# Two-block decoder forward pass: mLSTM, causal attention, and convolutional gated feed-forward layers

A Trainium2 kernel in Tile, and a series of changes to it. Each change is traced through the code, then its result is given.

The kernel carries 256 tokens through an mLSTM block, a gated feed-forward layer with a short convolution, a causal attention block and a second such layer, with the residual stream kept transposed in `hT`. Projection weights arrive by DMA in `wraw`, and `unit` splits them into `F32R` high and low parts, so that TensorE forms each product from three partial products that accumulate in PSUM. ScalarE and VectorE evacuate the sums, and with GpSimd they apply norms, gates and softmax, and split the results for the next projection. TensorE runs in program order, and `mix` places small side tasks between the matmuls of a large projection. The pools `const`, `keep`, `wraw`, `wsp` and `work` stay open throughout, each phase adds two pools of its own, and slot releases and tracked dependencies order the engines.

## The inputs

The reference program's inputs, by name, type and shape:

~~~text
x: float32 [1, 256, 1024]
a_norm: float32 [1, 1024]
a_w_in: float32 [1, 1024, 3080]
a_b_gates: float32 [1, 2, 4]
a_h_norm: float32 [1, 1024]
a_w_out: float32 [1, 1024, 1024]
kv_norm: float32 [1024]
w_kv: float32 [1024, 2048]
k_norm: float32 [128]
b_norm: float32 [1, 1024]
b_w_q: float32 [1, 1024, 1024]
b_q_norm: float32 [1, 128]
b_w_o: float32 [1, 1024, 1024]
f_norm: float32 [2, 1024]
f_w_up: float32 [2, 1024, 5632]
f_conv_w: float32 [2, 3, 5632]
f_conv_b: float32 [2, 5632]
f_w_down: float32 [2, 2816, 1024]
~~~

## The kernel

This version passes the check below.

~~~python
import math
from contextlib import ExitStack
import numpy as np
import concourse.bass as bass
import concourse.tile as tile
from concourse import mybir
from concourse._compat import with_exitstack
from concourse.masks import make_identity
F32 = mybir.dt.float32
F32R = mybir.dt.float32r
BF16 = mybir.dt.bfloat16
AF = mybir.ActivationFunctionType
OP = mybir.AluOpType
AX = mybir.AxisListType
P = 128
D = 1024
S = 256
KD = D // P
NT = S // P
FF = 2816
KF = FF // P
MH = 4
MQ = 128
MV = 256
AH = 8
DH = 128
ROT = 32
HALF = 16
EPS = 1e-6
BIG = 1e30
L = 2
DEFER = 3
AHEAD = 2
GROUP = 4
HOLD = 4
WARM = 8
WHOLE = 6
PIECES = 2
C_KVNORM, C_BNORM, C_FNORM, C_HN = 0, 8, 16, 32
C_KG, C_QG = 40, 41
C_CW = 42
C_CB = C_CW + L * 3 * 2 * KF
N_PAR = C_CB + L * 2 * KF
C_WG, C_ANORM = 0, KD * 2 * MH
N_FIRST = C_ANORM + KD
R_G, R_KG, R_QG = 0, 2 * MH, 2 * MH + ROT
N_ROW = 2 * MH + 2 * ROT
class Once:
    def __init__(self, make):
        self.make, self.made = make, None
    def __call__(self):
        if self.made is None:
            self.made = self.make()
        return self.made
def mix(steps, items=()):
    items, now = list(items), 0.0
    for cost, step in steps:
        while items and items[0][0] <= now:
            items.pop(0)[1]()
        step()
        now += cost
    for _, item in items:
        item()
@with_exitstack
def yoco_kernel(ctx: ExitStack, tc: tile.TileContext, A, out):
    nc = tc.nc
    ctx.enter_context(tc.manual_schedule(engines={mybir.EngineType.PE}))
    const = ctx.enter_context(tc.tile_pool(name="const", bufs=1))
    keep = ctx.enter_context(tc.tile_pool(name="keep", bufs=1))
    wraw = ctx.enter_context(tc.tile_pool(name="wraw", bufs=3))
    wsp = ctx.enter_context(tc.tile_pool(name="wsp", bufs=4))
    work = ctx.enter_context(tc.tile_pool(name="work", bufs=2))
    pacc = ctx.enter_context(tc.tile_pool(name="pacc", bufs=5, space=bass.MemoryType.PSUM))
    pmis = ctx.enter_context(tc.tile_pool(name="pmis", bufs=3, space=bass.MemoryType.PSUM))
    hT = keep.tile([P, KD, S], F32, name="hT")
    fst = const.tile([P, N_FIRST], F32, name="fst")
    par = const.tile([P, N_PAR], F32, name="par")
    row = const.tile([P, N_ROW], F32, name="row")
    rope = const.tile([P, NT, 2, ROT], F32, name="rope")
    raw0 = wraw.tile([P, 2048], F32, name="raw")
    nc.sync.dma_start(hT[:, 0], A["xT"][:, 0])
    nc.sync.dma_start(fst, A["first"])
    nc.sync.dma_start(hT[:, 1], A["xT"][:, 1])
    for j in range(4):
        c = slice(j * 512, (j + 1) * 512)
        nc.sync.dma_start(raw0[:, c], A["w_kq"][0, :, c])
        if j < 3:
            k = slice(2 * j + 2, 2 * j + 4)
            nc.sync.dma_start(hT[:, k], A["xT"][:, k])
    raw1 = wraw.tile([P, 2048], F32, name="raw")
    for j in range(2):
        c = slice(j * 1024, (j + 1) * 1024)
        nc.sync.dma_start(raw1[:, c], A["w_kq"][1, :, c])
        if j == 0:
            nc.sync.dma_start(row, A["row"].to_broadcast([P, N_ROW]))
    wgs = wsp.tile([P, 2048], F32R, name="hi")[:, :KD * P]
    mhalf = const.tile([P, 8], F32, name="mhalf")
    nc.gpsimd.memset(mhalf, -0.5)
    nc.scalar.activation(const.tile([P, 1], F32, name="tables"), mhalf[:, :1], AF.Exp)
    warm = const.tile([P, 512], BF16, name="warm")
    nc.vector.memset(warm, 0.0)
    for j in range(WARM):
        ps = pmis.tile([P, 512], F32, name="mis")
        nc.tensor.matmul(ps, warm[:, :P], warm, start=True, stop=True)
    nc.gpsimd.memset(wgs.bitcast(F32), 0.0)
    ident = const.tile([P, P], F32, name="ident")
    make_identity(nc, ident)
    both8 = const.tile([P, 2 * MH], F32, name="both8")
    nc.gpsimd.tensor_tensor(out=both8, in0=ident[:, :2 * MH], in1=ident[:, 2 * MH:4 * MH], op=OP.add)
    sel = const.tile([P, MH, P], F32, name="sel")
    nc.gpsimd.memset(sel, 0.0)
    nc.gpsimd.affine_select(out=sel, in_=sel, pattern=[[-1, MH], [0, P]],
                            compare_op=OP.not_equal, fill=1.0, base=0, channel_multiplier=1)
    tri = const.tile([P, S], F32, name="tri")
    nc.gpsimd.memset(tri, 1.0)
    nc.gpsimd.affine_select(out=tri[:, :P], in_=tri[:, :P], pattern=[[1, P]],
                            compare_op=OP.is_ge, fill=0.0, base=0, channel_multiplier=-1)
    cmask = const.tile([P, S], F32, name="cmask")
    nc.gpsimd.memset(cmask, 0.0)
    nc.gpsimd.affine_select(out=cmask[:, :P], in_=cmask[:, :P], pattern=[[1, P]],
                            compare_op=OP.is_ge, fill=BIG, base=0, channel_multiplier=-1)
    identb = const.tile([P, P], BF16, name="identb")
    nc.gpsimd.tensor_copy(identb, ident)
    amaskf = const.tile([P, S], F32, name="amaskf")
    nc.gpsimd.memset(amaskf, 0.0)
    nc.gpsimd.affine_select(out=amaskf[:, P:], in_=amaskf[:, P:], pattern=[[-1, P]],
                            compare_op=OP.is_ge, fill=-BIG, base=0, channel_multiplier=1)
    amask = const.tile([P, S], BF16, name="amask")
    nc.gpsimd.tensor_copy(amask, amaskf)
    def unit(src, length, raw=None, pieces=PIECES):
        if raw is None:
            raw = wraw.tile([P, 2048], F32, name="raw")[:, :length]
            nc.sync.dma_start(raw, src)
        hi = wsp.tile([P, 2048], F32R, name="hi")[:, :length]
        lo = wsp.tile([P, 2048], F32R, name="lo")[:, :length]
        for j in range(pieces):
            c = slice(j * length // pieces, (j + 1) * length // pieces)
            nc.scalar.activation(hi[:, c], raw[:, c], AF.Copy)
            nc.vector.tensor_tensor(lo[:, c], raw[:, c], hi[:, c].bitcast(F32), OP.subtract)
        return hi, lo
    def split(hi, lo, src, g=None):
        if g is None:
            nc.scalar.activation(hi, src, AF.Copy)
            nc.vector.tensor_tensor(lo, src, hi.bitcast(F32), OP.subtract)
        else:
            nc.scalar.activation(hi, src, AF.Copy, scale=g)
            nc.vector.scalar_tensor_tensor(lo, src, g, hi.bitcast(F32), op0=OP.mult, op1=OP.subtract)
    def operand(pool, name, n):
        ts = [pool.tile([P, 2 * S], F32R, name=f"{name}{k}") for k in range(n)]
        return [t[:, :S] for t in ts], [t[:, S:] for t in ts], ts
    setA = operand(keep, "xa", KD)
    setB = operand(keep, "xb", KD)
    sqacc = keep.tile([P, S], F32, name="sqacc")
    def squares(k, eng):
        if k == 0:
            nc.scalar.activation(sqacc, hT[:, k], AF.Square)
        else:
            sq = work.tile([P, S], F32, name="sq")
            nc.scalar.activation(sq, hT[:, k], AF.Square)
            eng.tensor_tensor(out=sqacc, in0=sqacc, in1=sq, op=OP.add)
    def feed(k, gains):
        for col, (xh, xl, _) in gains:
            split(xh[k], xl[k], hT[:, k], par[:, col + k:col + k + 1])
        squares(k, nc.vector if k == KD - 1 else nc.gpsimd)
    class Rstd:
        def sums(self):
            ps = pmis.tile([P, 512], F32, name="mis")
            for t in range(NT):
                nc.tensor.matmul(ps[:, t:t + 1], sqacc[:, t * P:(t + 1) * P], tri[:, P:P + 1], start=True, stop=True)
            ms = work.tile([P, NT], F32, name="ms")
            nc.vector.tensor_scalar(ms, ps[:, :NT], 1.0 / D, EPS, op0=OP.mult, op1=OP.add)
            self.rc = work.tile([P, NT], F32, name="rc")
            nc.gpsimd.tensor_tensor(out=self.rc, in0=ms, in1=mhalf[:, :NT], op=OP.pow)
        def row(self):
            pb = pmis.tile([P, 512], F32, name="mis")
            for t in range(NT):
                nc.tensor.transpose(pb[:, t * P:(t + 1) * P], self.rc[:, t:t + 1].to_broadcast([P, P]), ident)
            self.rB = work.tile([P, S], F32, name="rB")
            nc.scalar.activation(self.rB, pb[:, :S], AF.Copy)
    def steps_w(ps, w, at, x, ks, kall, done=None, apart=True, alone=(True, True)):
        xh, xl, both = x
        def one(k):
            (hi, lo), p = w(), ps()
            c = slice(at(k), at(k) + P)
            last = k == kall - 1
            def high():
                if not apart:
                    for n, xs in enumerate((xh, xl)):
                        nc.tensor.matmul(p[:, :S], hi[:, c], xs[k], start=alone[0] and k == 0 and n == 0,
                                         stop=alone[1] and last and n == 1)
                    return
                nc.tensor.matmul(p, hi[:, c], both[k], start=k == 0, stop=last)
            if k == 0:
                high()
            nc.tensor.matmul(p[:, :S], lo[:, c], xh[k], start=False, stop=False)
            if k > 0:
                high()
            if last and done is not None:
                done(p)
        return [(0.32, lambda k=k: one(k)) for k in ks]
    def steps_x(t, units, x, done):
        xh, xl, _ = x
        ts = slice(t * P, (t + 1) * P)
        ps = Once(acc)
        def one(k):
            (hi, lo), p = units[k // 4](), ps()
            c = slice((k % 4) * 512, (k % 4 + 1) * 512)
            nc.tensor.matmul(p, xh[k][:, ts], hi[:, c], start=k == 0, stop=False)
            nc.tensor.matmul(p, xh[k][:, ts], lo[:, c], start=False, stop=False)
            nc.tensor.matmul(p, xl[k][:, ts], hi[:, c], start=False, stop=k == KD - 1)
            if k == KD - 1:
                done(t, p)
        return [(0.64, lambda k=k: one(k)) for k in range(KD)]
    def block_x(src, first, x, done):
        u = [Once(lambda j=j: unit(src[first + j], 2048)) for j in range(2)]
        return [s for t in range(NT) for s in steps_x(t, u, x, done)]
    def acc():
        return pacc.tile([P, 512], F32, name="acc")
    def whole(ps):
        y = work.tile([P, S], F32, name="whole", bufs=WHOLE)
        nc.scalar.activation(y, ps[:, S:], AF.Copy)
        nc.vector.tensor_tensor(y, ps[:, :S], y, OP.add)
        return y
    def mis():
        return pmis.tile([P, 512], F32, name="mis")
    def residual(n, ps, gains, apart=True):
        nc.vector.tensor_tensor(hT[:, n], ps[:, :S], hT[:, n], OP.add)
        if apart:
            nc.vector.tensor_tensor(hT[:, n], ps[:, S:], hT[:, n], OP.add)
        if gains is None:
            nc.sync.dma_start(out[:, n, :], hT[:, n])
        else:
            feed(n, gains)
    def project_out(src, x, gains, items):
        w = [Once(lambda u=u: unit(src[u], 2048)) for u in range(4)]
        ps = [Once(acc) for n in range(KD)]
        def st(n, ks):
            return steps_w(ps[n], w[n // 2], lambda k: k * 256 + (n % 2) * P, x, ks, KD,
                           lambda p: residual(n, p, gains, False), False)
        mix([s for n in range(GROUP) for s in st(n, range(KD // 2))], items)
        mix([s for n in range(GROUP) for s in st(n, range(KD // 2, KD))])
        for n in range(GROUP, KD):
            mix(st(n, range(KD)))
    def conv_ffn(l, gains):
        r = Rstd()
        with tc.tile_pool(name=f"ffn{l}", bufs=1, reuse_waits="tile") as fp, \
                tc.tile_pool(name=f"ffw{l}", bufs=2, reuse_waits="tile") as fw:
            act = operand(fp, "f", KF)
            ah, al, _ = act
            def conv(u, c):
                w = [par[:, C_CW + (l * 3 + j) * 2 * KF + c:][:, :1] for j in range(3)]
                b = par[:, C_CB + l * 2 * KF + c:][:, :1]
                y = fw.tile([P, S], F32, name="y", bufs=4)
                nc.scalar.activation(y, u, AF.Identity, bias=b, scale=w[2])
                for j in (1, 0):
                    d = 2 - j
                    nc.vector.scalar_tensor_tensor(y[:, d:], u[:, :S - d], w[j], y[:, d:],
                                                   op0=OP.mult, op1=OP.add)
                return y
            def finish(i, ps):
                if i < DEFER:
                    u = [work.tile([P, S], F32, name="whole", bufs=WHOLE) for half in range(2)]
                    for half in range(2):
                        nc.vector.tensor_tensor(u[half], ps()[:, half * S:(half + 1) * S], r.rB, OP.mult)
                else:
                    u = [whole(ps[half]()) for half in range(2)]
                y = [conv(u[half], half * KF + i) for half in range(2)]
                sg = fw.tile([P, S], F32, name="sg", bufs=2)
                nc.scalar.activation(sg, y[1], AF.Silu)
                a = fw.tile([P, S], F32, name="a", bufs=2)
                nc.gpsimd.tensor_tensor(out=a, in0=sg, in1=y[0], op=OP.mult)
                nc.scalar.activation(ah[i], a, AF.Copy)
                nc.gpsimd.tensor_tensor(out=al[i], in0=a, in1=ah[i].bitcast(F32), op=OP.subtract)
            def rescale():
                r.row()
                g0 = C_FNORM + l * KD
                for k in range(KD):
                    xs = fw.tile([P, S], F32, name="xs", bufs=4)
                    nc.vector.scalar_tensor_tensor(xs, hT[:, k], par[:, g0 + k:g0 + k + 1], r.rB,
                                                   op0=OP.mult, op1=OP.mult)
                    nc.scalar.activation(setB[0][k], xs, AF.Copy)
                    nc.gpsimd.tensor_tensor(out=setB[1][k], in0=xs, in1=setB[0][k].bitcast(F32), op=OP.subtract)
            def pair(i, ks):
                def place(half):
                    return ps[i][half] if i >= DEFER else lambda: ps[i]()[:, half * S:(half + 1) * S]
                return [s for half in range(2)
                        for s in steps_w(place(half), w[i], lambda k, half=half: k * 256 + half * P,
                                         setB if i >= DEFER else setA, ks, KD, apart=i >= DEFER,
                                         alone=(i >= DEFER or half == 0, i >= DEFER or half == 1))]
            w = [Once(lambda i=i: unit(A["w_up"][l, i], 2048)) for i in range(KF)]
            ps = [Once(acc) if i < DEFER else [Once(acc) for half in range(2)] for i in range(KF)]
            mix([s for k in range(KD) for i in range(AHEAD) for s in pair_k(pair, i, k)],
                [(4.4, r.sums), (6.0, rescale)])
            for i in range(AHEAD):
                finish(i, ps[i])
            for i in range(AHEAD, KF):
                mix(pair(i, range(KD)))
                finish(i, ps[i])
            wd = [Once(lambda i=i: unit(A["w_down"][l, i], 11 * P)) for i in range(2 * KD)]
            pd = [Once(acc) for n in range(KD)]
            def down(n, ks):
                apart = gains is not None or n < KD - 1
                return [s for k in ks for s in
                        steps_w(pd[n], wd[2 * n + k // 11], lambda q: (q % 11) * P, act, [k], KF,
                                lambda p: residual(n, p, gains, apart), apart)]
            for ks in (range(KF // 2), range(KF // 2, KF)):
                for n in range(HOLD):
                    mix(down(n, ks))
            for n in range(HOLD, KD):
                mix(down(n, range(KF)))
    def pair_k(pair, i, k):
        return pair(i, [k])
    wgv = wgs.rearrange("p (k m) -> p k m", k=KD)
    split(wgv[:, :, :2 * MH], wgv[:, :, 2 * MH:4 * MH],
          fst[:, :KD * 2 * MH].rearrange("p (k m) -> p k m", k=KD))
    for k in range(KD):
        split(setA[0][k], setA[1][k], hT[:, k], fst[:, C_ANORM + k:C_ANORM + k + 1])
    for k in range(KD):
        sq = work.tile([P, S], F32, name="sq") if k > 0 else sqacc
        nc.gpsimd.tensor_tensor(out=sq, in0=hT[:, k], in1=hT[:, k], op=OP.mult)
        if k > 0:
            nc.vector.tensor_tensor(sqacc, sqacc, sq, OP.add)
    with tc.tile_pool(name="mls", bufs=1, reuse_waits="tile") as mp, \
            tc.tile_pool(name="mlw", bufs=2, reuse_waits="tile") as mw:
        r = Rstd()
        psg = acc()
        grow = []
        lf = mp.tile([P, NT, MH], F32, name="lf")
        gs = mp.tile([P, NT, 2 * MH], F32, name="gs")
        fc = mp.tile([P, NT, MH], F32, name="fc")
        av = mp.tile([P, NT, MH], F32, name="av")
        em = mp.tile([P, NT, MH], F32, name="em")
        mxs = [mp.tile([P, P + S], F32, name="mx0"), mp.tile([MH, P + S], F32, name="mx1")]
        mx = [t[:MH] for t in mxs]
        nc.gpsimd.memset(mxs[0], 0.0)
        nc.gpsimd.memset(mx[1][:, :P], 0.0)
        mrow = mxs[0][:, P:]
        mh = mp.tile([P, S], F32R, name="mh")
        ml = mp.tile([P, S], F32R, name="ml")
        selr = mp.tile([P, MH, P], F32R, name="selr")
        for z in (mh, ml):
            nc.gpsimd.memset(z.bitcast(F32), 0.0)
        nc.scalar.activation(selr, sel, AF.Copy)
        E = [mp.tile([P, 384], F32, name=f"E{h}") for h in range(MH)]
        def gates():
            pt = mis()
            for t in range(NT):
                nc.tensor.matmul(pt[:, t * 2 * MH:(t + 1) * 2 * MH], grow[0][:, t * P:(t + 1) * P], both8,
                                 start=True, stop=True)
            for t in range(NT):
                nc.vector.scalar_tensor_tensor(gs[:, t], pt[:, t * 2 * MH:(t + 1) * 2 * MH], r.rc[:, t:t + 1],
                                               row[:, R_G:R_G + 2 * MH], op0=OP.mult, op1=OP.add)
            fg = gs[:, :, MH:]
            nc.vector.scalar_tensor_tensor(lf, fg, -1.0, fg, op0=OP.mult, op1=OP.min)
            nc.scalar.activation(lf, lf, AF.Exp)
            nc.scalar.activation(lf, lf, AF.Ln, bias=1.0)
            nc.vector.scalar_tensor_tensor(lf, fg, 0.0, lf, op0=OP.min, op1=OP.subtract)
        def sums_f():
            pf = mis()
            nc.tensor.matmul(pf[:, :MH], tri[:, :P], lf[:, 0], start=True, stop=True)
            nc.tensor.matmul(pf[:, MH:2 * MH], tri[:, P:], lf[:, 0], start=True, stop=False)
            nc.tensor.matmul(pf[:, MH:2 * MH], tri[:, :P], lf[:, 1], start=False, stop=True)
            nc.scalar.activation(fc.rearrange("p t h -> p (t h)"), pf[:, :NT * MH], AF.Copy)
            nc.gpsimd.tensor_tensor(out=av, in0=gs[:, :, :MH], in1=fc, op=OP.subtract)
        def maxima():
            pa = mis()
            for t in range(NT):
                nc.tensor.transpose(pa[:MH, t * P:(t + 1) * P], av[:, t], ident)
            nc.vector.tensor_scalar(mx[0][:, P:], pa[:MH, :S], 0.0, None, op0=OP.max)
            src = 0
            for step in range(8):
                d = 1 << step
                nc.vector.tensor_tensor(mx[1 - src][:, P:], mx[src][:, P:],
                                        mx[src][:, P - d:P + S - d], OP.max)
                src = 1 - src
            split(mh[:MH], ml[:MH], mrow[:MH])
        def floors():
            pc = mis()
            for t in range(NT):
                nc.tensor.transpose(pc[:, t * P:(t + 1) * P], mrow[:, t * P:(t + 1) * P], ident)
            nc.vector.tensor_tensor(em, pc[:, :S].rearrange("p (t h) -> p t h", t=NT)[:, :, :MH], fc, OP.add)
            nc.scalar.activation(em, em, AF.Exp, scale=-1.0)
        def decay(h):
            mb = mis()[:, :S]
            nc.tensor.matmul(mb, selr[:, h], mh, start=True, stop=False)
            nc.tensor.matmul(mb, selr[:, h], ml, start=False, stop=True)
            e = E[h]
            nc.vector.scalar_tensor_tensor(e[:, :S], mb, av[:, 0, h:h + 1], cmask,
                                           op0=OP.subtract, op1=OP.max)
            nc.vector.scalar_tensor_tensor(e[:, S:], mb[:, P:], av[:, 1, h:h + 1], cmask[:, :P],
                                           op0=OP.subtract, op1=OP.max)
            nc.scalar.activation(e, e, AF.Exp, scale=-1.0)
        kq = [mp.tile([P, S], F32, name=f"kq{j}") for j in range(2 * MH)]
        wk = [Once(lambda u=u: unit(A["w_kq"][u], 2048, *((raw0, 4), (raw1, 2), (), ())[u])) for u in range(4)]
        pk = [Once(acc) for j in range(2 * MH)]
        def kq_done(j):
            nc.vector.tensor_tensor(kq[j], whole(pk[j]()), r.rB, OP.mult)
        def kq_steps(j):
            return steps_w(pk[j], wk[j // 2], lambda k: k * 256 + (j % 2) * P, setA, range(KD), KD,
                           (lambda p: kq_done(j)) if j > 2 else None)
        def row_done():
            r.row()
            for j in range(3):
                kq_done(j)
        def gate_step(k):
            nc.tensor.matmul(psg, wgs[:, k * P:(k + 1) * P], setA[2][k], start=k == 0, stop=k == KD - 1)
            if k == KD - 1:
                grow.append(whole(psg))
        sg = [(0.22, lambda k=k: gate_step(k)) for k in range(KD)]
        s0, s1 = kq_steps(0), kq_steps(1)
        mix([s for k in range(KD) for s in (sg[k], s0[k], s1[k])])
        mix(kq_steps(2)[:1])
        nc.sync.dma_start(par, A["par"])
        mix(kq_steps(2)[1:] + [s for j in range(3, 8) for s in kq_steps(j)],
            [(1.5, r.sums), (3.2, gates), (3.2, row_done), (9.6, sums_f), (14.0, maxima)])
        PT = [[mp.tile([P, 384], F32R, name=f"PT{h}{j}") for j in range(2)] for h in range(MH)]
        def scores(h):
            ps = mis()
            kT, qT = kq[h], kq[MH + h]
            nc.tensor.matmul(ps[:, :S], kT[:, :P], qT, start=True, stop=True)
            nc.tensor.matmul(ps[:, S:384], kT[:, P:], qT[:, P:], start=True, stop=True)
            nc.vector.scalar_tensor_tensor(E[h], ps[:, :384], MQ ** -0.5, E[h], op0=OP.mult, op1=OP.mult)
            hi, lo = PT[h]
            nc.scalar.activation(hi, E[h], AF.Copy)
            nc.gpsimd.tensor_tensor(out=lo, in0=E[h], in1=hi.bitcast(F32), op=OP.subtract)
        V = [[mp.tile([P, MH, MV + 2], F32R, name=f"V{t}{j}") for j in range(2)] for t in range(NT)]
        for t in range(NT):
            for j in range(2):
                nc.gpsimd.memset(V[t][j][:, :, MV:].bitcast(F32), 0.0)
            nc.gpsimd.memset(V[t][0][:, :, MV:MV + 1].bitcast(F32), 1.0)
        def v_done(nb):
            def done(t, ps):
                hi, lo = (v[:, 2 * nb:2 * nb + 2, :MV] for v in V[t])
                p = ps.rearrange("p (h d) -> p h d", h=2)
                nc.scalar.activation(hi, p, AF.Copy, scale=r.rc[:, t:t + 1])
                nc.vector.scalar_tensor_tensor(lo, p, r.rc[:, t:t + 1], hi.bitcast(F32),
                                               op0=OP.mult, op1=OP.subtract)
            return done
        hs = {}
        ssh = mp.tile([P, MH, NT], F32, name="ssh")
        rh = mp.tile([P, MH, NT], F32, name="rh")
        def head(h, t):
            pn = mis()[:, :MV + 2]
            cs = [slice(0, P)] if t == 0 else [slice(P, S), slice(S, 384)]
            for j, c in enumerate(cs):
                for n, (x, v) in enumerate(((0, 0), (0, 1), (1, 0))):
                    nc.tensor.matmul(pn, PT[h][x][:, c], V[j][v][:, h], start=j == 0 and n == 0,
                                     stop=j == t and n == 2)
            pn = pn[:, :MV + 1]
            dn = mw.tile([P, 1], F32, name="dn")
            nc.vector.tensor_scalar(dn, pn[:, MV:], -1.0, em[:, t, h:h + 1],
                                    op0=OP.mult, op1=OP.max)
            nc.vector.tensor_tensor(dn, pn[:, MV:], dn, OP.max)
            nc.vector.reciprocal(dn, dn)
            y = kq[t * MH + h]
            nc.scalar.activation(y, pn[:, :MV], AF.Copy, scale=dn)
            junk = mw.tile([P, MV], F32, name="junk")
            nc.scalar.activation(junk, y, AF.Square, accum_out=ssh[:, h, t:t + 1])
            hs[h, t] = y
            if t == NT - 1:
                nc.vector.tensor_scalar(rh[:, h], ssh[:, h], 1.0 / MV, EPS, op0=OP.mult, op1=OP.add)
                nc.gpsimd.tensor_tensor(out=rh[:, h], in0=rh[:, h], in1=mhalf[:, :NT], op=OP.pow)
        def o_done(nb):
            def done(t, ps):
                og = mw.tile([P, 512], F32, name="og")
                nc.scalar.activation(og, ps, AF.Sigmoid, scale=r.rc[:, t:t + 1])
                for h in (2 * nb, 2 * nb + 1):
                    y = hs[h, t]
                    nc.vector.scalar_tensor_tensor(y, y, rh[:, h, t:t + 1], og[:, (h % 2) * MV:(h % 2 + 1) * MV],
                                                   op0=OP.mult, op1=OP.mult)
            return done
        def turn(h):
            pt = pmis.tile([P, 2, S], F32, name="mis")
            for t in range(NT):
                for j in range(2):
                    nc.tensor.transpose(pt[:, j, t * P:(t + 1) * P], hs[h, t][:, j * P:(j + 1) * P], ident)
            for j in range(2):
                n = 2 * h + j
                split(setB[0][n], setB[1][n], pt[:, j], par[:, C_HN + n:C_HN + n + 1])
        def at(t0, dt, fn, args):
            return [(t0 + dt * i, lambda a=a: fn(*a)) for i, a in enumerate(args)]
        mix(block_x(A["w_vo"], 0, setA, v_done(0)))
        nc.sync.dma_start(rope, A["rope"])
        mix(block_x(A["w_vo"], 2, setA, v_done(1)),
            at(1.8, 0.6, decay, [(h,) for h in range(MH)]) + [(4.2, floors)]
            + at(5.1, 1.2, scores, [(h,) for h in range(MH)]))
        mix(block_x(A["w_vo"], 4, setA, o_done(0)), at(0.9, 1.05, head, [(h, t) for h in range(MH) for t in range(NT)]))
        mix(block_x(A["w_vo"], 6, setA, o_done(1)), at(2.6, 1.3, turn, [(0,), (1,)]))
        project_out(A["w_out"], setB, [(C_FNORM, setA)], at(2.8, 1.3, turn, [(2,), (3,)]))
    tab = const.tile([P, 2, NT, 2, ROT], F32, name="tab")
    gcol = const.tile([P, 2], F32, name="gcol")
    nc.gpsimd.tensor_copy(gcol, par[:, C_KG:C_KG + 2])
    nc.gpsimd.memset(gcol[:ROT], 1.0)
    for i in range(2):
        g = row[:, R_KG + i * ROT:R_KG + (i + 1) * ROT]
        nc.gpsimd.tensor_tensor(out=tab[:, i, :, 0], in0=rope[:, :, 0], op=OP.mult,
                                in1=g[:, None].to_broadcast([P, NT, ROT]))
        for a in range(2):
            ha, hb = slice(a * HALF, (a + 1) * HALF), slice((1 - a) * HALF, (2 - a) * HALF)
            nc.gpsimd.tensor_tensor(out=tab[:, i, :, 1, ha], in0=rope[:, :, 1, ha], op=OP.mult,
                                    in1=g[:, None, hb].to_broadcast([P, NT, HALF]))
    conv_ffn(0, [(C_KVNORM, setA), (C_BNORM, setB)])
    with tc.tile_pool(name="att", bufs=1, reuse_waits="tile") as mp, \
            tc.tile_pool(name="atw", bufs=2, reuse_waits="tile") as mw:
        r = Rstd()
        kqT = [mp.tile([P, AH, S], F32, name=nm) for nm in ("kT", "qT")]
        kT, qT = kqT
        ys = {}
        cq = mp.tile([P, NT, 2, 4], F32, name="cq")
        ncq = mp.tile([P, NT, 2, 4], F32, name="ncq")
        def heads(i, nb):
            def done(t, ps):
                y = mw.tile([P, 4, DH], F32, name=f"y{t}")
                yf = y.rearrange("p h d -> p (h d)")
                nc.scalar.activation(yf, ps, AF.Copy, scale=r.rc[:, t:t + 1])
                sq = mw.tile([P, 4, DH], F32, name="sq4")
                nc.scalar.activation(sq.rearrange("p h d -> p (h d)"), yf, AF.Square)
                def factor():
                    ss = mw.tile([P, 4], F32, name="ss")
                    nc.vector.tensor_reduce(ss, sq, AX.X, OP.add)
                    nc.vector.tensor_scalar(ss, ss, 1.0 / DH, EPS, op0=OP.mult, op1=OP.add)
                    c = mw.tile([P, 4], F32, name="c")
                    nc.gpsimd.tensor_tensor(out=c, in0=ss, in1=mhalf[:, :4], op=OP.pow)
                    return c
                if i == 0:
                    c = factor()
                    nc.vector.tensor_tensor(y, y, c[:, :, None].to_broadcast([P, 4, DH]), OP.mult)
                r1 = mw.tile([P, 4, 2, HALF], F32, name="r1")
                r2 = mw.tile([P, 4, 2, HALF], F32, name="r2")
                y2 = y[:, :, :ROT].rearrange("p h (a b) -> p h a b", a=2)
                cs = tab[:, i, t, 0, :].rearrange("p (a b) -> p a b", a=2)[:, None].to_broadcast([P, 4, 2, HALF])
                nc.vector.tensor_tensor(r1, y2, cs, OP.mult)
                for a in range(2):
                    sn = tab[:, i, t, 1, a * HALF:(a + 1) * HALF][:, None].to_broadcast([P, 4, HALF])
                    nc.vector.tensor_tensor(r2[:, :, a], y2[:, :, 1 - a], sn, OP.mult)
                nc.vector.tensor_tensor(y2, r1, r2, OP.add)
                if i == 1:
                    c = factor()
                    nc.vector.tensor_scalar(cq[:, t, nb], c, DH ** -0.5, None, op0=OP.mult)
                    nc.vector.tensor_scalar(ncq[:, t, nb], c, -(DH ** -0.5), None, op0=OP.mult)
                ys[i, nb, t] = y
            return done
        def turn(i, nb, t):
            pt = pmis.tile([P, 4, P], F32, name="mis")
            for h in range(4):
                nc.tensor.transpose(pt[:, h], ys[i, nb, t][:, h], ident)
            nc.scalar.activation(kqT[i][:, 4 * nb:4 * nb + 4, t * P:(t + 1) * P], pt, AF.Copy,
                                 scale=gcol[:, i:i + 1])
        prs = [mp.tile([P, 384], F32, name=f"pr{h}") for h in range(AH)]
        TS = ((0, slice(0, P)), (1, slice(P, 384)))
        def logits(h):
            ps = acc()
            nc.tensor.matmul(ps[:, :P], identb, amask[:, P:], start=True, stop=False)
            nc.tensor.matmul(ps[:, :P], qT[:, h, :P], kT[:, h, :P], start=False, stop=True)
            nc.tensor.matmul(ps[:, P:384], identb, amask, start=True, stop=False)
            nc.tensor.matmul(ps[:, P:384], qT[:, h, P:], kT[:, h], start=False, stop=True)
            pr = prs[h]
            st = mw.tile([P, 4, NT], F32, name="st")
            for t, c in TS:
                nc.vector.tensor_reduce(st[:, 0, t:t + 1], ps[:, c], AX.X, OP.max)
            nc.vector.tensor_tensor(st[:, 1], st[:, 0], ncq[:, :, h // 4, h % 4], OP.mult)
            for t, c in TS:
                nc.scalar.activation(pr[:, c], ps[:, c], AF.Exp, bias=st[:, 1, t:t + 1],
                                     scale=cq[:, t, h // 4, h % 4:h % 4 + 1], accum_out=st[:, 2, t:t + 1])
            nc.vector.reciprocal(st[:, 3], st[:, 2])
            for t, c in TS:
                nc.vector.tensor_scalar(pr[:, c], pr[:, c], st[:, 3, t:t + 1], None, op0=OP.mult)
        def turn_p(h):
            pt = mis()
            for j in range(3):
                nc.tensor.transpose(pt[:, j * P:(j + 1) * P], prs[h][:, j * P:(j + 1) * P], ident)
            nc.scalar.activation(prs[h], pt[:, :384], AF.Copy)
        V = [mp.tile([P, D], F32, name=f"V{t}") for t in range(NT)]
        def v_done(nb):
            return lambda t, ps: nc.scalar.activation(
                V[t][:, nb * 512:(nb + 1) * 512], ps, AF.Copy, scale=r.rc[:, t:t + 1])
        def values(h):
            po, pT = mis(), prs[h]
            hc = slice(h * DH, (h + 1) * DH)
            nc.tensor.matmul(po[:, :P], V[0][:, hc], pT[:, :P], start=True, stop=True)
            nc.tensor.matmul(po[:, P:S], V[0][:, hc], pT[:, P:S], start=True, stop=False)
            nc.tensor.matmul(po[:, P:S], V[1][:, hc], pT[:, S:], start=False, stop=True)
            split(setB[0][h], setB[1][h], po[:, :S])
        def it(t, fn, *a):
            return (t, lambda: fn(*a))
        W = A["w_kqv"]
        mix(block_x(W, 0, setA, heads(0, 0)), [it(4.4, r.sums)])
        mix(block_x(W, 2, setA, heads(0, 1)), [it(3.5, turn, 0, 0, 0), it(8.5, turn, 0, 0, 1)])
        mix(block_x(W, 4, setB, heads(1, 0)), [it(3.5, turn, 0, 1, 0), it(8.5, turn, 0, 1, 1), it(9.2, turn, 1, 0, 0)])
        mix(block_x(W, 6, setB, heads(1, 1)),
            [it(4.5, turn, 1, 0, 1)] + [it(6.0 + 1.2 * h, logits, h) for h in range(4)])
        mix(block_x(W, 8, setA, v_done(0)),
            [it(0.5, turn, 1, 1, 0), it(1.0, turn_p, 0), it(2.2, turn_p, 1), it(3.6, turn_p, 2),
             it(4.8, turn_p, 3), it(5.2, turn, 1, 1, 1)] + [it(6.2 + 1.2 * h, logits, 4 + h) for h in range(4)])
        mix(block_x(W, 10, setA, v_done(1)),
            [it(1.0 + h, values, h) for h in range(4)] + [it(5.0 + h, turn_p, 4 + h) for h in range(4)])
        project_out(A["w_o"], setB, [(C_FNORM + KD, setA)], [it(1.0 + 0.6 * h, values, 4 + h) for h in range(4)])
    conv_ffn(1, None)
def _cols(w):
    k, n = w.shape
    return w.reshape(k // P, P, n // 256, 256).transpose(2, 1, 0, 3).reshape(n // 256, P, -1)
def _rows(w):
    k, n = w.shape
    return w.reshape(2, 4, P, n // 512, 512).transpose(3, 0, 2, 1, 4).reshape(n // 256, P, 2048)
def _layout(i):
    f = np.float32
    q, k, v, o = 512, 512, 1024, 1024
    w = i["a_w_in"][0]
    wq, wk, wv, wo = w[:, :512], w[:, 512:1024], w[:, 1024:2048], w[:, 2048:3072]
    wg = w[:, 3072:3080]
    col = lambda a: a.reshape(-1, P).T
    par = [col(i["kv_norm"]), col(i["b_norm"][0]), col(i["f_norm"]), col(i["a_h_norm"][0]),
           col(i["k_norm"]), col(i["b_q_norm"][0]), col(i["f_conv_w"]), col(i["f_conv_b"])]
    pos = np.arange(S, dtype=f)
    inv = np.float32(500000.0) ** (-np.arange(0, ROT, 2, dtype=f) / np.float32(ROT))
    ang = pos[:, None] * inv[None, :]
    c, s = np.cos(ang), np.sin(ang)
    rope = np.stack([np.concatenate([c, c], 1), np.concatenate([-s, s], 1)], 1)
    up = []
    for l in range(L):
        u = i["f_w_up"][l].reshape(KD, P, 2, KF, P)
        up.append(u.transpose(3, 1, 0, 2, 4).reshape(KF, P, 2048))
    dn = []
    for l in range(L):
        d = i["f_w_down"][l].reshape(2, 11, P, KD, P)
        dn.append(d.transpose(3, 0, 2, 1, 4).reshape(2 * KD, P, 11 * P))
    wkv = i["w_kv"]
    arrays = {
        "xT": i["x"][0].T.reshape(KD, P, S).transpose(1, 0, 2),
        "first": np.concatenate([wg.reshape(KD, P, 8).transpose(1, 0, 2).reshape(P, -1),
                                 col(i["a_norm"][0])], 1),
        "par": np.concatenate(par, 1),
        "row": np.concatenate([i["a_b_gates"][0].reshape(-1), i["k_norm"][:ROT], i["b_q_norm"][0, :ROT]])[None],
        "rope": rope.astype(f).reshape(NT, P, 2, ROT).transpose(1, 0, 2, 3),
        "w_kq": np.concatenate([_cols(wk), _cols(wq)]),
        "w_vo": np.concatenate([_rows(wv), _rows(wo)]),
        "w_out": _cols(i["a_w_out"][0]),
        "w_kqv": np.concatenate([_rows(wkv[:, :D]), _rows(i["b_w_q"][0]), _rows(wkv[:, D:])]),
        "w_o": _cols(i["b_w_o"][0]),
        "w_up": np.stack(up),
        "w_down": np.stack(dn),
    }
    return {n: np.ascontiguousarray(a) for n, a in arrays.items()}
def kernel(**inputs):
    import concourse.bacc as _bacc
    from concourse.bass_utils import run_bass_kernel_spmd as _run
    arrays = _layout({n: np.asarray(a) for n, a in inputs.items()})
    nc = _bacc.Bacc("TRN2", target_bir_lowering=False, num_devices=1)
    aps = {n: nc.dram_tensor(n, a.shape, mybir.dt.from_np(a.dtype), kind="ExternalInput").ap()
           for n, a in arrays.items()}
    out = nc.dram_tensor("outT", (P, KD, S), F32, kind="ExternalOutput").ap()
    with tile.TileContext(nc, schedule_with_timeline_sim=True) as tc:
        yoco_kernel(tc, aps, out)
    r = _run(nc, [arrays], core_ids=[0])
    o = r.results[0]["outT"]
    return o.transpose(2, 1, 0).reshape(1, S, D)
~~~

## The check

Each version is built for the chip and then run in the instruction-level simulator with its race detector on. The run must end, and the outputs must be finite and agree with the reference within bounds. A version can fail by a data race (a PSUM bank conflict among them), a semaphore race, a deadlock, NaN or inf, wrong values, a read of memory that it has not written, or a refusal by the build. The simulator fills memory that was never written with NaN and refuses most reads of bytes that still belong to an earlier tile. Tile gives a tile its slot at its first write; tiles of one tag take their slots in the order in which the code first writes them, while other ready work may be reordered; a deadlock over slots is found when the kernel is built.

## Change 1, to the kernel above

~~~diff
--- before.py
+++ after.py
@@ -34,7 +34,7 @@
 GROUP = 4
 HOLD = 4
 WARM = 8
-WHOLE = 6
+WHOLE = 4
 PIECES = 2
 C_KVNORM, C_BNORM, C_FNORM, C_HN = 0, 8, 16, 32
 C_KG, C_QG = 40, 41
@@ -107,25 +107,17 @@
     make_identity(nc, ident)
     both8 = const.tile([P, 2 * MH], F32, name="both8")
     nc.gpsimd.tensor_tensor(out=both8, in0=ident[:, :2 * MH], in1=ident[:, 2 * MH:4 * MH], op=OP.add)
-    sel = const.tile([P, MH, P], F32, name="sel")
-    nc.gpsimd.memset(sel, 0.0)
-    nc.gpsimd.affine_select(out=sel, in_=sel, pattern=[[-1, MH], [0, P]],
-                            compare_op=OP.not_equal, fill=1.0, base=0, channel_multiplier=1)
     tri = const.tile([P, S], F32, name="tri")
     nc.gpsimd.memset(tri, 1.0)
     nc.gpsimd.affine_select(out=tri[:, :P], in_=tri[:, :P], pattern=[[1, P]],
                             compare_op=OP.is_ge, fill=0.0, base=0, channel_multiplier=-1)
-    cmask = const.tile([P, S], F32, name="cmask")
-    nc.gpsimd.memset(cmask, 0.0)
-    nc.gpsimd.affine_select(out=cmask[:, :P], in_=cmask[:, :P], pattern=[[1, P]],
-                            compare_op=OP.is_ge, fill=BIG, base=0, channel_multiplier=-1)
     identb = const.tile([P, P], BF16, name="identb")
     nc.gpsimd.tensor_copy(identb, ident)
-    amaskf = const.tile([P, S], F32, name="amaskf")
+    amaskf = const.tile([P, P], F32, name="amaskf")
     nc.gpsimd.memset(amaskf, 0.0)
-    nc.gpsimd.affine_select(out=amaskf[:, P:], in_=amaskf[:, P:], pattern=[[-1, P]],
+    nc.gpsimd.affine_select(out=amaskf, in_=amaskf, pattern=[[-1, P]],
                             compare_op=OP.is_ge, fill=-BIG, base=0, channel_multiplier=1)
-    amask = const.tile([P, S], BF16, name="amask")
+    amask = const.tile([P, P], BF16, name="amask")
     nc.gpsimd.tensor_copy(amask, amaskf)
     def unit(src, length, raw=None, pieces=PIECES):
         if raw is None:
@@ -175,7 +167,7 @@
             pb = pmis.tile([P, 512], F32, name="mis")
             for t in range(NT):
                 nc.tensor.transpose(pb[:, t * P:(t + 1) * P], self.rc[:, t:t + 1].to_broadcast([P, P]), ident)
-            self.rB = work.tile([P, S], F32, name="rB")
+            self.rB = work.tile([P, S], F32, name="rB", bufs=1)
             nc.scalar.activation(self.rB, pb[:, :S], AF.Copy)
     def steps_w(ps, w, at, x, ks, kall, done=None, apart=True, alone=(True, True)):
         xh, xl, both = x
@@ -323,6 +315,14 @@
     with tc.tile_pool(name="mls", bufs=1, reuse_waits="tile") as mp, \
             tc.tile_pool(name="mlw", bufs=2, reuse_waits="tile") as mw:
         r = Rstd()
+        sel = mp.tile([P, MH, P], F32, name="sel")
+        nc.gpsimd.memset(sel, 0.0)
+        nc.gpsimd.affine_select(out=sel, in_=sel, pattern=[[-1, MH], [0, P]],
+                                compare_op=OP.not_equal, fill=1.0, base=0, channel_multiplier=1)
+        cmask = mp.tile([P, S], F32, name="cmask")
+        nc.gpsimd.memset(cmask, 0.0)
+        nc.gpsimd.affine_select(out=cmask[:, :P], in_=cmask[:, :P], pattern=[[1, P]],
+                                compare_op=OP.is_ge, fill=BIG, base=0, channel_multiplier=-1)
         psg = acc()
         grow = []
         lf = mp.tile([P, NT, MH], F32, name="lf")
@@ -503,8 +503,8 @@
     with tc.tile_pool(name="att", bufs=1, reuse_waits="tile") as mp, \
             tc.tile_pool(name="atw", bufs=2, reuse_waits="tile") as mw:
         r = Rstd()
-        kqT = [mp.tile([P, AH, S], F32, name=nm) for nm in ("kT", "qT")]
-        kT, qT = kqT
+        kqT = [[mp.tile([P, AH, S], F32R, name=f"{nm}T{part}") for part in ("h", "l")] for nm in ("k", "q")]
+        (kh, kl), (qh, ql) = kqT
         ys = {}
         cq = mp.tile([P, NT, 2, 4], F32, name="cq")
         ncq = mp.tile([P, NT, 2, 4], F32, name="ncq")
@@ -513,7 +513,7 @@
                 y = mw.tile([P, 4, DH], F32, name=f"y{t}")
                 yf = y.rearrange("p h d -> p (h d)")
                 nc.scalar.activation(yf, ps, AF.Copy, scale=r.rc[:, t:t + 1])
-                sq = mw.tile([P, 4, DH], F32, name="sq4")
+                sq = mw.tile([P, 4, DH], F32, name="sq4", bufs=1)
                 nc.scalar.activation(sq.rearrange("p h d -> p (h d)"), yf, AF.Square)
                 def factor():
                     ss = mw.tile([P, 4], F32, name="ss")
@@ -544,16 +544,18 @@
             pt = pmis.tile([P, 4, P], F32, name="mis")
             for h in range(4):
                 nc.tensor.transpose(pt[:, h], ys[i, nb, t][:, h], ident)
-            nc.scalar.activation(kqT[i][:, 4 * nb:4 * nb + 4, t * P:(t + 1) * P], pt, AF.Copy,
-                                 scale=gcol[:, i:i + 1])
+            hi, lo = (x[:, 4 * nb:4 * nb + 4, t * P:(t + 1) * P] for x in kqT[i])
+            split(hi, lo, pt, gcol[:, i:i + 1])
         prs = [mp.tile([P, 384], F32, name=f"pr{h}") for h in range(AH)]
         TS = ((0, slice(0, P)), (1, slice(P, 384)))
         def logits(h):
             ps = acc()
-            nc.tensor.matmul(ps[:, :P], identb, amask[:, P:], start=True, stop=False)
-            nc.tensor.matmul(ps[:, :P], qT[:, h, :P], kT[:, h, :P], start=False, stop=True)
-            nc.tensor.matmul(ps[:, P:384], identb, amask, start=True, stop=False)
-            nc.tensor.matmul(ps[:, P:384], qT[:, h, P:], kT[:, h], start=False, stop=True)
+            for t, c in TS:
+                q = slice(t * P, (t + 1) * P)
+                keys = slice(0, (t + 1) * P)
+                for n, (x, y) in enumerate(((qh, kh), (qh, kl), (ql, kh))):
+                    nc.tensor.matmul(ps[:, c], x[:, h, q], y[:, h, keys], start=n == 0, stop=False)
+                nc.tensor.matmul(ps[:, c.stop - P:c.stop], identb, amask, start=False, stop=True)
             pr = prs[h]
             st = mw.tile([P, 4, NT], F32, name="st")
             for t, c in TS:
@@ -577,8 +579,7 @@
         def values(h):
             po, pT = mis(), prs[h]
             hc = slice(h * DH, (h + 1) * DH)
-            nc.tensor.matmul(po[:, :P], V[0][:, hc], pT[:, :P], start=True, stop=True)
-            nc.tensor.matmul(po[:, P:S], V[0][:, hc], pT[:, P:S], start=True, stop=False)
+            nc.tensor.matmul(po[:, :S], V[0][:, hc], pT[:, :S], start=True, stop=False)
             nc.tensor.matmul(po[:, P:S], V[1][:, hc], pT[:, S:], start=False, stop=True)
             split(setB[0][h], setB[1][h], po[:, :S])
         def it(t, fn, *a):
~~~

The change splits attention keys and queries into `F32R` high and low parts, adds a 128-column `amask` last, merges two `values` matmuls, moves `sel` and `cmask` into `mls`, and trims several buffers. Two things are to be checked: whether all pools open during the `att` phase fit in SBUF together, and whether each PSUM column in `logits` and `values` starts fresh and accumulates exactly its own terms.

`att` and `atw` open beside five pools. Per partition, small tiles rounded up to 32 bytes, `const` takes 7.25 KiB, `keep` 41, `wraw` 24, `wsp` 64 and `work` 7.125: 143.375. `att` holds four 8 KiB `kqT` parts, eight 1.5 KiB `prs`, two 4 KiB `V` and 0.125 of factors: 52.125. `atw` holds 8 for `y0` and `y1`, 2 for `sq4`, 2 for `r1` and `r2`, 0.1875 for `ss`, `c` and `st`: 12.1875. The sum is 207.6875, under the 224 − 16 = 208 KiB of the Trainium skill's SBUF page.

In `logits`, `start=n == 0` opens columns 0–127, then 128–383. By the Trainium skill's PSUM page the second start clears the bank's written-bits and no data, and the first group's four matmuls are already issued. `c.stop - P:c.stop` adds the mask to 0–127 and 256–383, the diagonal blocks, whose bits are set. In `values` one start covers columns 0–255 with `V[0]`; `V[1]` adds to `P:S` alone, its causal share. The trimmed tags close no cycle: `gates` frees the first `whole` tile before `kq_done(3)` needs a fifth slot, each `finish` and each `Square` into `sq4` waits only on earlier ones, and each later `rB` write follows, through `hT`, every read of the row before it.

Verdict: it passes the check.

Result: the version passed the check.

## Change 2, to the kernel above

~~~diff
--- before.py
+++ after.py
@@ -513,7 +513,7 @@
                 y = mw.tile([P, 4, DH], F32, name=f"y{t}")
                 yf = y.rearrange("p h d -> p (h d)")
                 nc.scalar.activation(yf, ps, AF.Copy, scale=r.rc[:, t:t + 1])
-                sq = mw.tile([P, 4, DH], F32, name="sq4")
+                sq = mw.tile([P, 4, DH], F32, name="sq4", bufs=1)
                 nc.scalar.activation(sq.rearrange("p h d -> p (h d)"), yf, AF.Square)
                 def factor():
                     ss = mw.tile([P, 4], F32, name="ss")
~~~

The change gives the attention tile `sq4`, which holds the squares of a projected block, one slot instead of the two of its pool. Two things are to be checked: whether each `tensor_reduce` in `factor` reads the squares of its own block before the next `Square` overwrites them, and whether the wait for the `sq4` slot forms no cycle with the slots of `y0` and `y1`.

In `done`, ScalarE copies `ps` into `yf`, and `Square` fills `sq` from it. The only reader of `sq` is `nc.vector.tensor_reduce(ss, sq, AX.X, OP.add)`, written at once for `i == 0` and after four rotary operations for `i == 1`. `done` runs eight times, so each `Square` after the first needs the release of the single slot, and that release depends on the previous block's reduction. Every reduction reads its own squares.

That reduction needs its own `sq` and one of two `ss` slots, and nothing of the following block. `y0` and `y1` have two slots and four tiles each. The third tiles, from `heads(1, 0)`, wait for `turn(0, 0, 0)` and `turn(0, 0, 1)`, items of the mix over `block_x(W, 2, ...)`. The fourth, from `heads(1, 1)`, wait for `turn(0, 1, 0)` and `turn(0, 1, 1)`, items of the mix over `block_x(W, 4, ...)`. Each turn transposes a block already projected, whose factors come from earlier squares. All waits point to earlier blocks, and no cycle closes.

Verdict: it passes the check.

Result: the version passed the check.

## Change 3, on top of change 1

~~~diff
--- before.py
+++ after.py
@@ -34,7 +34,7 @@
 GROUP = 4
 HOLD = 4
 WARM = 8
-WHOLE = 4
+WHOLE = 6
 PIECES = 2
 C_KVNORM, C_BNORM, C_FNORM, C_HN = 0, 8, 16, 32
 C_KG, C_QG = 40, 41
~~~

The change raises `WHOLE` from 4 to 6, so the `work` pool keeps six slots for tiles of the tag `whole`. Two things are to be checked: whether the `work` pool and the `att` and `atw` pools, with the split `kqT` tiles, fit in SBUF beside the other open pools, and whether the `ffn` and `ffw` pools fit there in their phase.

Per partition, small tiles rounded up to 32 bytes, `const` takes 7.25 KiB, `keep` 41, `wraw` 24 and `wsp` 64. `work` holds two `sq`, one `rB` and six `whole` of 1 KiB each, with 0.125 for `ms` and `rc`: 9.125. These five pools total 145.375. `att` adds four `kqT` parts of 8 KiB, eight `prs` of 1.5, two `V` of 4 and 0.125 for `cq` and `ncq`: 52.125, which makes 197.5. The Trainium skill's SBUF page counts 224 − 16 = 208 KiB as usable, so at most 10.5 remain. `atw` needs 8 for `y0` and `y1`, 2 for `sq4`, 2 for `r1` and `r2`, and 0.1875 for `ss`, `c` and `st`: 12.1875. The sum is 209.6875, and `atw` cannot be placed.

`ffn` holds 22 tiles of 2 KiB, and `ffw` twelve of 1 KiB: 56, for a total of 201.375, which fits. `mls` and `mlw`, at 52.375 and 6.0625, reach 203.8125 and fit too. The pools opened earlier are placed, and the build stops at `atw`.

Verdict: the build refuses it.

Result: the version was refused by the build.

~~~text
ValueError: Not enough space for pool "atw" with 12.1875 kb per partition, max_allocated=0 in MemoryType.SB. There was 10.34375 kb per partition left
  Pool allocated at kernel.py:504
  line 654, in kernel: yoco_kernel(tc, aps, out)
~~~

## Change 4, to the kernel above

~~~diff
--- before.py
+++ after.py
@@ -175,7 +175,7 @@
             pb = pmis.tile([P, 512], F32, name="mis")
             for t in range(NT):
                 nc.tensor.transpose(pb[:, t * P:(t + 1) * P], self.rc[:, t:t + 1].to_broadcast([P, P]), ident)
-            self.rB = work.tile([P, S], F32, name="rB")
+            self.rB = work.tile([P, S], F32, name="rB", bufs=1)
             nc.scalar.activation(self.rB, pb[:, :S], AF.Copy)
     def steps_w(ps, w, at, x, ks, kall, done=None, apart=True, alone=(True, True)):
         xh, xl, both = x
~~~

The change gives the tile `rB`, the row of reciprocal norms that `Rstd.row` writes, one slot instead of two. Two things are to be checked: whether every `kq_done` read of the first `rB` can finish without needing the write in the next `Rstd.row`, and whether `rescale` and the deferred `finish` calls read the `rB` of their own `conv_ffn`.

`row` runs three times: in `row_done` and in the `rescale` of each `conv_ffn`. The first `rB` has eight readers, `kq_done(0)` to `kq_done(7)`, which write `kq[j]`. `scores(h)` multiplies `kq[h]` with `kq[MH + h]`, `head` uses the resulting `PT[h]`, `turn` splits the heads into `setB`, and `project_out` sums all eight parts of `setB` into `hT`. The squares of `hT` form `sqacc`, from which comes the `rc` that the second `row` transposes. Data alone puts the second write after all eight reads, and no read needs it.

`r` is local to each `conv_ffn`. `rescale` calls `r.row()` ahead of its eight reads of `r.rB`, and it is an item of the first mix, ahead of `finish(0)`. The branch `if i < DEFER` reads `r.rB` twice in each of three `finish` calls. These 14 reads feed `setB` and `act`; `setB` feeds the remaining parts of `act`, and every `down` sum consumes all of `act` on its way to `hT` and the third `row`. The third write follows them too, so each reader sees its own row.

Verdict: it passes the check.

Result: the version passed the check.

## Change 5, to the kernel above

~~~diff
--- before.py
+++ after.py
@@ -34,7 +34,7 @@
 GROUP = 4
 HOLD = 4
 WARM = 8
-WHOLE = 6
+WHOLE = 4
 PIECES = 2
 C_KVNORM, C_BNORM, C_FNORM, C_HN = 0, 8, 16, 32
 C_KG, C_QG = 40, 41
~~~

The change lowers `WHOLE` from 6 to 4, so tiles of the tag `whole` share four slots in the `work` pool. Two things are to be checked: whether the `whole` tile in `grow` can be released by `gates` before `kq_done` needs its slot, and whether the two `whole` tiles of each `finish` are released by `conv` without waiting on a later `finish`.

`grow` holds the first `whole` tile. Among the items, `(3.2, gates)` stands before `(3.2, row_done)`, and `gates` reads `grow[0]` in two matmuls that need only it, `both8` and a `mis` bank. `row_done` calls `r.row()`, then `kq_done(0)` to `kq_done(2)`, tiles two to four in the three other slots. Tile five belongs to `kq_done(3)`, which runs in the mix's fifteenth step, at time 4.48, after both items. It takes the slot that `gates` frees. Each `kq_done` frees its own tile by the multiply with `r.rB`, so tiles six to nine wait only on earlier ones.

Each `finish` writes two `whole` tiles, and `conv` reads each three times: one `AF.Identity` and two `scalar_tensor_tensor` into `y`. `y` has four slots, two per `finish`, emptied by `AF.Silu` and the GpSimd product through `sg` and `a`, two slots each, into `ah[i]` and `al[i]`, which have a tile per `i`. Four `whole` slots hold two `finish` calls, and `finish(i)` waits for `finish(i - 2)`, never for a later one.

Verdict: it passes the check.

Result: the version passed the check.
